# A change to a kernel

A Trainium2 kernel in raw Bass. Each change is traced through the code before it is run; then its result is given, and at the end why.

## The inputs

From the reference program:

~~~python
D_MODEL = 2048
BATCH = 1
SEQ = 256
DEPTH = 1
ATT_HEAD_DIM = 128
ATT_HEADS_PER_GROUP = 8
DILATION_GROUPS = ((128, 1), (512, 4), (2048, 16))
N_ATT_GROUPS = len(DILATION_GROUPS)
ATT_GROUP_WIDTH = ATT_HEADS_PER_GROUP * ATT_HEAD_DIM
ROPE_DIM = ATT_HEAD_DIM // 4
ROPE_THETA = 500000.0
ATT_BLOCK = 128
RET_HEADS = 8
RET_QK_DIM = D_MODEL // 16
RET_V_DIM = 2 * RET_QK_DIM
RET_CHUNK = 128
RET_ROT_BASE = 10000.0
N_EXPERT_GROUPS = 4
EXPERTS_PER_GROUP = 8
N_EXPERTS = N_EXPERT_GROUPS * EXPERTS_PER_GROUP
TOP_K = 2
EXPERT_HIDDEN = D_MODEL // 4
MOE_BLOCK = 128
ALPHA = (2.0 * DEPTH) ** 0.25
BETA = (8.0 * DEPTH) ** -0.25
LN_EPS = 1e-5
NEG_INF = -1e30
IN_SPLITS = (N_ATT_GROUPS * ATT_GROUP_WIDTH,) * 3 + (RET_HEADS * RET_QK_DIM,) * 2 + (RET_HEADS * RET_V_DIM,) * 2 + (D_MODEL,) * 2
IN_WIDTH = sum(IN_SPLITS)
kernel_name = "hybrid_dilated_attn_retention_hmoe_deepnorm"
_drawn_inputs = setup_inputs
def setup_inputs(seed: int = 0) -> dict:
    key = jax.random.key(seed)
    ks = jax.random.split(key, 17)
    f32 = jnp.float32
    L, D = DEPTH, D_MODEL
    nrm = lambda k, shape, scale: jax.random.normal(k, shape, f32) * scale
    return {
        "x": nrm(ks[0], (BATCH, SEQ, D), 1.0),
        "positions": jnp.broadcast_to(jnp.arange(SEQ, dtype=jnp.int32), (BATCH, SEQ)),
        "w_in": nrm(ks[1], (L, D, IN_WIDTH), D ** -0.5),
        "w_branch_attn": nrm(ks[2], (L, ATT_GROUP_WIDTH, D), ATT_GROUP_WIDTH ** -0.5),
        "w_branch_ret": nrm(ks[3], (L, RET_HEADS * RET_V_DIM, D), (RET_HEADS * RET_V_DIM) ** -0.5),
        "w_out": nrm(ks[4], (L, D, D), BETA * D ** -0.5),
        "ln1_scale": 1.0 + nrm(ks[5], (L, D), 0.02),
        "ln1_bias": nrm(ks[6], (L, D), 0.02),
        "w_group_router": nrm(ks[7], (L, D, N_EXPERT_GROUPS), D ** -0.5),
        "b_group_router": nrm(ks[8], (L, N_EXPERT_GROUPS), 0.01),
        "w_expert_router": nrm(ks[9], (L, N_EXPERT_GROUPS, D, EXPERTS_PER_GROUP), D ** -0.5),
        "b_expert_router": nrm(ks[10], (L, N_EXPERT_GROUPS, EXPERTS_PER_GROUP), 0.01),
        "w_expert_gate": nrm(ks[11], (L, N_EXPERTS, D, EXPERT_HIDDEN), D ** -0.5),
        "w_expert_up": nrm(ks[12], (L, N_EXPERTS, D, EXPERT_HIDDEN), D ** -0.5),
        "w_expert_down": nrm(ks[13], (L, N_EXPERTS, EXPERT_HIDDEN, D), BETA * EXPERT_HIDDEN ** -0.5),
        "ln2_scale": 1.0 + nrm(ks[14], (L, D), 0.02),
        "ln2_bias": nrm(ks[15], (L, D), 0.02),
    }
def setup_inputs(seed=0):
    import zlib
    import numpy as np
    out = dict(_drawn_inputs(seed))
    spreads = {}
    factors = {'b_group_router': 18.636, 'b_expert_router': 8.0, 'ln2_scale': 7.768, 'ln2_bias': 7.664}
    for name, (base, spread) in spreads.items():
        noise = np.random.default_rng([zlib.crc32(name.encode()), seed]).standard_normal(out[name].shape)
        drawn = base * np.exp(spread * noise) if base else spread * noise
        out[name] = __import__('jax').numpy.asarray(drawn.astype(out[name].dtype))
    for name, factor in factors.items():
        out[name] = (out[name] * factor).astype(out[name].dtype)
    return out
~~~

## The kernel

This version passes the check below. Parts that the changes do not touch are left out, as marked.

~~~python
import math
from contextlib import ExitStack
import numpy as np
import concourse.bass as bass
from concourse import mybir
F32 = mybir.dt.float32
F32R = mybir.dt.float32r
I32 = mybir.dt.int32
ALU = mybir.AluOpType
ACT = mybir.ActivationFunctionType
AX_X = mybir.AxisListType.X
P = 128
SEQ = 256
TOK = SEQ // P
D = 2048
KD = D // P
CH = 512
DH = 128
GROUPS = ((128, 1), (512, 4), (2048, 16))
NG = len(GROUPS)
HEADS = 8
HH = HEADS // 2
RV = 256
ROT_A = 16
ROT_R = 64
AW = HEADS * DH
RW = HEADS * RV
NE, NGRP, EPG = 32, 4, 8
HID = 512
KH = HID // P
ROWS = 64
ASSIGN = SEQ * 2
MORE = ASSIGN // ROWS
ALPHA = 2.0 ** 0.25
LN_EPS = 1e-5
NEG = -1e30
Q_A, K_A, V_A = 0, NG * AW, 2 * NG * AW
Q_R = 3 * NG * AW
K_R = Q_R + AW
V_R = K_R + AW
G_R = V_R + RW
GATE_A = G_R + RW
GATE_B = GATE_A + D
CHUNKS = (
# ... lines 45 to 52 left out
NC = len(CHUNKS)
KT = 2
TPC = KD // KT
TILES = NC * TPC
RING = 4
ROTS = [c for c in range(NC) if CHUNKS[c][0] in ("qa", "ka", "qr", "kr")]
GRS = [c for c in range(NC) if CHUNKS[c][0] == "gr"]
NATS = sorted(ROTS + GRS)
PLAIN = [c for c in range(NC) if c not in NATS]
NP = len(PLAIN)
LAG = 2
READ = {c: TPC * c + TPC - 1 + LAG for c in range(NC)}
ATT_AT = [65, 84, 97, 110]
RET_AT = [121 + 6 * h for h in range(HH)]
TURNS = sorted([(READ[c] + 3 + 3 * t, "chunk", c, t) for c in ROTS for t in range(TOK)]
               + [(ATT_AT[h] + 13, "head", h, 0) for h in range(HH)])
NT = len(TURNS)
BR_TILES = (AW + RW) // P // KT
BR = 4 * BR_TILES
OUT = 4 * TPC
T2 = 2 * TILES
T3 = T2 + BR
T4 = T3 + OUT
KQ = 4
QS = KD // KQ
WR_LOADS = QS * (1 + NGRP) + 4
EARLY_AT = (20, 25, 30)
EARLY_SLOTS = (4, 5, 9)
KEYS = NG * P + NG * SEQ
C_MASK, C_ID = 0, KEYS
C_TRI = C_ID + P
C_INV = C_TRI + P
NI = ROT_A + ROT_R
C_QS = C_INV + NI
C_KS = C_QS + 2 * TOK * HH
C_END = C_KS + 2 * TOK * HH
R_IOTA = 0
R_U = R_IOTA + ASSIGN
R_ONE = R_U + P
R_E = R_ONE + P
R_P = R_E + NE
R_ROW = R_P + 1
R_ID = R_ROW + 1
R_END = R_ID + P
def constants():
    t = np.arange(P)
    first = np.zeros((P, C_END), np.float32)
    col = 0
    for tile in range(TOK):
        q = tile * P + t[:, None]
# ... lines 103 to 130 left out
def build(nc, x, positions, w_in, w_branch_attn, w_branch_ret, w_out, ln1_scale, ln1_bias,
          w_group_router, b_group_router, w_expert_router, b_expert_router, w_expert_gate,
          w_expert_up, w_expert_down, ln2_scale, ln2_bias, consts, route_consts, out):
    KB = 1024
    base = (nc.sbuf_base + 63) // 64 * 64
    def at(name, kb, shape, dtype=F32):
        return nc.alloc_sbuf_tensor_at(name, [P, *shape], dtype, offset=base + int(kb * KB) // 32 * 32)
    ctx = ExitStack()
    arena = ctx.enter_context(nc.sbuf_tensor("arena", [P, nc.sbuf_bytes_remaining // 4 - 8], F32))
    del arena
    XH = at("XH", 0, [KD, SEQ], F32R)
    XL = at("XL", 16, [KD, SEQ], F32R)
    RAW = at("RAW", 32, [RING, KT, CH])
    WH = at("WH", 48, [RING, KT, CH], F32R)
    WL = at("WL", 64, [RING, KT, CH], F32R)
    GT = at("GT", 80, [2, 2, TOK, 2 * CH])
    QT = at("QT", 96, [NG, HH, SEQ])
    KTT = at("KTT", 108, [NG, HH, SEQ])
    VA = at("VA", 120, [NG, TOK, CH])
    QRT = at("QRT", 132, [HH, SEQ])
    KRT = at("KRT", 136, [HH, SEQ])
    VR = at("VR", 140, [2, TOK, CH])
    GR = at("GR", 148, [2, TOK, CH])
    OT = at("OT", 156, [HEADS, SEQ])
    RT = at("RT", 164, [2 * HEADS, SEQ])
    NAT = at("NAT", 180, [TOK, CH])
    TH = at("TH", 184, [TOK, CH])
    SM = at("SM", 188, [KEYS])
    PT = at("PT", 192.5, [KEYS])
    ST = at("ST", 188, [NG * P])
    RN = at("RN", 192.5, [TOK, RV])
    CST = at("CST", 197, [C_END])
    ON = at("ON", 203.2, [TOK, DH])
    COS_A = at("COS_A", 204.2, [TOK, 2 * ROT_A])
    SIN_A = at("SIN_A", 204.45, [TOK, 2 * ROT_A])
    COS_R = at("COS_R", 204.7, [TOK, 2 * ROT_R])
    SIN_R = at("SIN_R", 205.7, [TOK, 2 * ROT_R])
    MX = at("MX", 206.7, [TOK])
    NM = at("NM", 206.75, [TOK])
    SUM = at("SUM", 206.8, [TOK])
    RS = at("RS", 206.85, [TOK])
    EPS = at("EPS", 207.75, [TOK])
    BST = at("BST", 206.9, [TOK, 6])
    MV = at("MV", 206.95, [TOK, 2])
    VE = at("VE", 207.0, [TOK])
    RSTD = at("RSTD", 207.05, [TOK])
    HALFN = at("HALFN", 207.1, [TOK])
    XN = at("XN", 96, [TOK, D])
    POSI = at("POSI", 132, [TOK], I32)
    POSF = at("POSF", 132.1, [TOK])
    ANG = at("ANG", 133, [TOK, NI])
    TURN = at("TURN", 134, [2, TOK, NI])
    RED = at("RED", 136, [2, TOK, NI])
    TRIG = at("TRIG", 138, [2, TOK, NI])
    RH = at("RH", 0, [2 * HEADS, SEQ], F32R)
    RL = at("RL", 16, [2 * HEADS, SEQ], F32R)
    OH = at("OH", 132, [HEADS, SEQ], F32R)
    OL = at("OL", 140, [HEADS, SEQ], F32R)
    MT = at("MT", 164, [KD, SEQ])
    MH = at("MH", 0, [KD, SEQ], F32R)
    ML = at("ML", 16, [KD, SEQ], F32R)
    Z = at("Z", 180, [TOK, D])
    XC = at("XC", 176, [TOK, CH])
    W = at("W", 80, [12, 4 * CH])
    X1T = at("X1T", 0, [KD, SEQ])
    ZH = at("ZH", 36, [TOK, D], F32R)
    ZL = at("ZL", 52, [TOK, D], F32R)
    XT = at("XT", 0, [KD, ASSIGN + ROWS])
    RC = at("RC", 196, [R_END])
    WR = at("WR", 199.75, [KD, NGRP + NE])
    LSB = at("LSB", 202.05, [2, KD])
    BR_B = at("BR_B", 202.2, [NGRP + NE])
    SEL = at("SEL", 72, [TOK, ASSIGN], F32R)
    SELF = at("SELF", 68, [TOK, ASSIGN])
# ... lines 205 to 208 left out
    NHF = at("NHF", 202.75, [TOK])
    NMR = at("NMR", 202.82, [TOK])
    LTS = at("LTS", 76, [SEQ])
    LOG = at("LOG", 77, [TOK, NGRP + NE])
    small_kb = [202.88]
    def small(name, shape, dtype=F32):
        t = at(name, small_kb[0], shape, dtype)
        small_kb[0] += max(4, int(np.prod(shape)) * 4 + 31) // 32 * 32 / KB + 32 / KB
        assert small_kb[0] < 207.7
        return t
    G4 = small("G4", [TOK, NGRP])
    GMX = small("GMX", [TOK])
    GSUM = small("GSUM", [TOK])
    GOH = small("GOH", [TOK, NGRP])
    GIX = small("GIX", [TOK])
# ... lines 224 to 226 left out
    PICK = small("PICK", [2, TOK, NE])
    V1 = small("V1", [TOK])
    V2 = small("V2", [TOK])
    IX = small("IX", [2, TOK])
    WT = small("WT", [2, TOK])
    A = small("A", [2, TOK, NE])
    LATER = at("LATER", 78, [2, TOK, NE])
    AC = small("AC", [TOK, NE])
    CUM = small("CUM", [TOK, NE])
    NS = small("NS", [NE])
    PA = small("PA", [NE])
    PB = small("PB", [NE])
    START = small("START", [NE])
    NOV = small("NOV", [NE])
    OVS = small("OVS", [NE])
    OVE = small("OVE", [NE])
    RANK = small("RANK", [TOK, NE])
    XPOS = small("XPOS", [2, TOK])
    YPOS = small("YPOS", [2, TOK])
    BLK = small("BLK", [TOK, NE])
    VAL = small("VAL", [4])
    ITAB = small("ITAB", [2 * MORE + 1 + NE], I32)
    XE = at("XE", 36, [KD, ROWS])
    TG = at("TG", 40, [HID])
    SG = at("SG", 42, [HID])
    HB = at("HB", 44, [HID])
    HT = at("HT", 46, [KH, ROWS])
    YH = at("YH", 48, [2 * CH], F32R)
    YL = at("YL", 72, [2 * CH], F32R)
# ... lines 256 to 259 left out
    DIAG = at("DIAG", 68, [2, 2 * TOK, P])
    HIT = at("HIT", 68, [2, SEQ])
    HITW = at("HITW", 70, [2, SEQ])
    GS = at("GS", 76, [SEQ], F32R)
    YPR = at("YPR", 176, [2 * SEQ])
    WTR = at("WTR", 178, [2 * SEQ])
# ... lines 266 to 269 left out
    PBASE = at("PBASE", 78.8, [1])
    WROW = at("WROW", 78.9, [1])
    PS = ctx.enter_context(nc.psum_tensor("PS", [P, 8, CH], F32))
    S0, S1, S2, TB = 4, 5, 6, 7
    PL = 2 * P
    PST, PNS = 0, NE
    def sem(name):
        return ctx.enter_context(nc.semaphore(name))
# ... lines 278 to 295 left out
    m_high, m_low = sem("m_high"), sem("m_low")
    rc_landed, wr_landed, ln_stats, ln_rstd, nmr_ready, zn_dve, zn_act = (
        sem("rc_landed"), sem("wr_landed"), sem("ln_stats"), sem("ln_rstd"), sem("nmr_ready"),
        sem("zn_dve"), sem("zn_act"))
    z_high, z_low, z_turned, x1_act, x1_dve, logits, lt_read, lt_turned = (
        sem("z_high"), sem("z_low"), sem("z_turned"), sem("x1_act"), sem("x1_dve"), sem("logits"),
# ... lines 302 to 306 left out
        sem("g_max"), sem("g_exp"), sem("v_diff"), sem("v_exp"), sem("assigned"), sem("counted"),
        sem("val_ready"), sem("row_done"), sem("table_ready"))
    sel_ready, xt_sums, xt_stored, pad_done = sem("sel_ready"), sem("xt_sums"), sem("xt_stored"), sem("pad_done")
    w_landed = [sem(f"w_landed{c}") for c in range(12)]
    w_used, xe_ready, tanh_done, h_ready, h_turned, ht_ready = (
        sem("w_used"), sem("xe_ready"), sem("tanh_done"), sem("h_ready"),
        sem("h_turned"), sem("ht_ready"))
    y_act, y_dve, g_ready, spread, added = (sem("y_act"), sem("y_dve"), sem("g_ready"),
# ... lines 315 to 323 left out
    w_o_k = w_out.rearrange("l (k p) n -> p (l k) n", p=P)
    gate_w = w_expert_gate.rearrange("l e (j p k) h -> p (l e) j (k h)", p=P, k=KQ)
    up_w = w_expert_up.rearrange("l e (j p k) h -> p (l e) j (k h)", p=P, k=KQ)
    down_w = w_expert_down.rearrange("l e (k p) d -> p (l e) k d", p=P)
    def channels(row, k):
        return row.rearrange("p (j c k) -> p j k c", j=QS, k=KQ)[:, k // KQ, k % KQ]
    def turn_index(kind, a, t=0):
        return next(n for n, (_, kd, b, u) in enumerate(TURNS) if (kd, b, u) == (kind, a, t))
    def load_tile(eng, tile, i, src):
        eng.wait_ge(lo_done, tile + 1)
        eng.dma_start(RAW[:, i % RING], src).then_inc(raw_landed[i % RING], 16)
    def split_high(act, tile, i, turn):
        act.wait_ge(raw_landed[i % RING], (turn + i // RING) * 16 + 16)
        act.wait_ge(tile_used, tile + 1)
        act.activation(WH[:, i % RING], RAW[:, i % RING], ACT.Copy).then_inc(hi_done, 1)
    def split_low(dve, tile, i):
        dve.wait_ge(hi_done, tile + 1)
        dve.tensor_tensor(WL[:, i % RING], RAW[:, i % RING], WH[:, i % RING].bitcast(F32),
                          ALU.subtract).then_inc(lo_done, 1)
    def multiply_tile(pe, tile, i, high, low, k0, bank, first, last):
        pe.wait_ge(lo_done, tile + RING + 1)
        for j in range(KT):
            for t in range(TOK):
                hs, ls = (s[:, k0 + j, t * P:(t + 1) * P] for s in (high, low))
                wh, wl = WH[:, i % RING, j], WL[:, i % RING, j]
                end = last and j == KT - 1
                pe.matmul(PS[:, bank + t], hs, wh, start=first and j == 0, stop=False)
                pe.matmul(PS[:, bank + t], hs, wl, start=False, stop=False)
                mm = pe.matmul(PS[:, bank + t], ls, wh, start=False, stop=end)
        mm.then_inc(tile_used, 1)
        return mm
    block = ctx.enter_context(nc.Block())
    @block.sync
    def _(sp):
# ... lines 358 to 360 left out
        for q in range(4):
            sp.dma_start(XN[:, :, q * CH:(q + 1) * CH], x_rows[:, :, q * CH:(q + 1) * CH]).then_inc(x_landed[q], 16)
        sp.sem_inc(lo_done, RING)
        with sp.Fori(0, 2) as half:
            for c, (_, _, col, step) in enumerate(CHUNKS):
                for i in range(TPC):
                    load_tile(sp, half * TILES + c * TPC + i, i,
                              w_in_k[:, KT * i:KT * i + KT, bass.ds(half * step + col, CH)])
        def load_slot(item, expert, c):
            sp.wait_ge(w_used, item * 12 + c + 1)
            if c < 2 * QS:
                src = (gate_w, up_w)[c % 2]
                sp.dma_start(W[:, c], src[:, bass.ds(expert, 1), c // 2, :]
                             .rearrange("p e n -> p (e n)")).then_inc(w_landed[c], 16)
            else:
                sp.dma_start(W[:, c], down_w[:, bass.ds(expert, 1), c - 8, :]
                             .rearrange("p e d -> p (e d)")).then_inc(w_landed[c], 16)
        def load_expert(item, expert):
            for c in range(12):
                load_slot(item, expert, c)
        for n in range(BR):
            j, i = divmod(n, BR_TILES)
            src, k = (w_a_k, i) if i < AW // P // KT else (w_r_k, i - AW // P // KT)
            load_tile(sp, T2 + n, n, src[:, KT * k:KT * k + KT, j * CH:(j + 1) * CH])
            if n == 20:
                sp.wait_ge(b_low, 3 * HEADS)
            if n in EARLY_AT:
                load_slot(0, 0, EARLY_SLOTS[EARLY_AT.index(n)])
        late = [c for c in range(12) if c not in EARLY_SLOTS]
        for n in range(OUT):
            j, i = divmod(n, TPC)
            load_tile(sp, T3 + n, n, w_o_k[:, KT * i:KT * i + KT, j * CH:(j + 1) * CH])
# ... lines 393 to 398 left out
            if n == 9:
                sp.wait_ge(y_read, 8)
                sp.wait_ge(m_turned, 8)
                sp.dma_start(RC[:], route_consts).then_inc(rc_landed, 16)
                for j in range(QS):
                    ks = slice(KQ * j, KQ * j + KQ)
                    sp.dma_start(WR[:, ks, 0:NGRP],
                                 w_group_router.rearrange("l (j p k) g -> p (l j) k g", p=P, k=KQ)[:, j],
                                 allow_slow_non_contiguous=True).then_inc(wr_landed, 16)
                    for g in range(NGRP):
                        sp.dma_start(WR[:, ks, NGRP + EPG * g:NGRP + EPG * g + EPG],
                                     w_expert_router[:, g].rearrange("l (j p k) e -> p (l j) k e", p=P, k=KQ)[:, j],
                                     allow_slow_non_contiguous=True).then_inc(wr_landed, 16)
                for m, v in enumerate((ln1_scale, ln1_bias)):
                    sp.dma_start(LSB[:, m].rearrange("p (j k) -> p j k", k=KQ),
                                 v.rearrange("l (j p k) -> p (l j) k", p=P, k=KQ),
                                 allow_slow_non_contiguous=True).then_inc(wr_landed, 16)
                sp.dma_start(BR_B[:, 0:NGRP], b_group_router.broadcast_to((P, NGRP))).then_inc(wr_landed, 16)
                sp.dma_start(BR_B[:, NGRP:NGRP + NE], b_expert_router.rearrange("l g e -> l (g e)")
                             .broadcast_to((P, NE))).then_inc(wr_landed, 16)
            if n >= 10 and n % 2 == 0 and (n - 10) // 2 < len(late):
                load_slot(0, 0, late[(n - 10) // 2])
        sp.wait_ge(tile_used, T4 + RING)
        sp.dma_start(S1B[:], ln1_scale.broadcast_to((P, D))).then_inc(s1_landed, 16)
        sp.dma_start(B1B[:], ln1_bias.broadcast_to((P, D))).then_inc(s1_landed, 16)
# ... lines 424 to 430 left out
        with sp.If(n_more > 0):
            with sp.Fori(0, MORE) as i:
                with sp.If(i < n_more):
                    expert = sp.value_load(ITAB[0:1, bass.ds(i, 1)], min_val=0, max_val=NE - 1)
                    load_expert(i + NE, expert)
        for n in range(2 * TOK):
            sp.wait_ge(rows_done, n + 1)
# ... lines 438 to 440 left out
    @block.tensor
    def _(pe):
        ident = CST[:, C_ID:C_ID + P]
        pe.sem_inc(w_used, 12)
        pe.wait_ge(c_landed, 16)
        for b in range(8):
            if b % 2 == 0:
# ... lines 448 to 454 left out
        def chunk_read(half, c):
            if c in NATS:
                pe.wait_ge(nat_ready, half * len(NATS) + NATS.index(c) + 1)
            else:
                pe.wait_ge(sums_read, half * NP + PLAIN.index(c) + 2)
        def att_scores(half, h):
            pe.wait_ge(turn_read, half * NT + turn_index("chunk", 2 * NG - 1, 1) + 2)
            if h:
                pe.wait_ge(o_norm, half * HH + h)
            for t in range(TOK):
                n = (t + 1) * P
                for g in range(NG):
                    dst = PS[:, S0, g * P:g * P + n] if t == 0 else (
                        PS[:, S1:S2 + 1].rearrange("p b n -> p (b n)")[:, g * n:(g + 1) * n])
                    mm = pe.matmul(dst, QT[:, g, h, t * P:(t + 1) * P], KTT[:, g, h, 0:n],
                                   start=True, stop=True)
            mm.then_inc(scored, 1)
        def att_turn(half, h):
            pe.wait_ge(exped, half * HH + h + 1)
            for n in range(9):
                bank, col = (S0, n) if n < 3 else (S1 + (n - 3) // 4, (n - 3) % 4)
                mm = pe.transpose(PS[:, bank, col * P:(col + 1) * P], SM[:, n * P:(n + 1) * P], ident)
            mm.then_inc(p_turned, 1)
        def att_values(half, h):
            pe.wait_ge(pt_act, half * HH + h + 1)
            pe.wait_ge(pt_dve, half * HH + h + 1)
            chunk_read(half, 3 * NG - 1)
            for t in range(TOK):
                terms = [(g, k) for g in range(NG) for k in range(t + 1)]
                for n, (g, k) in enumerate(terms):
                    blk = g if t == 0 else 3 + 2 * g + k
                    mm = pe.matmul(PS[:, S0, t * P:(t + 1) * P], PT[:, blk * P:(blk + 1) * P],
                                   VA[:, g, k, h * DH:(h + 1) * DH],
                                   start=n == 0, stop=n == len(terms) - 1)
            mm.then_inc(o_done, 1)
        def ret_scores(half, h):
            pe.wait_ge(turn_read, half * NT + turn_index("chunk", 3 * NG + 1, 1) + 2)
            if h == 0:
                pe.wait_ge(o_norm, half * HH + HH)
            else:
                pe.wait_ge(r_masked, half * HH + h)
            pe.matmul(PS[:, S0, 0:SEQ], KRT[:, h, 0:P], QRT[:, h, :], start=True, stop=True)
            pe.matmul(PS[:, S0, SEQ:SEQ + P], KRT[:, h, P:SEQ], QRT[:, h, P:SEQ], start=True,
                      stop=True).then_inc(r_scored, 1)
        def ret_values(half, h):
            pe.wait_ge(r_masked, half * HH + h + 1)
            chunk_read(half, 3 * NG + 3)
            if h:
                pe.wait_ge(r_norm, half * HH + h)
            for t in range(TOK):
                for k in range(t + 1):
                    c0 = t * P if k == 0 else SEQ
                    mm = pe.matmul(PS[:, S1, t * RV:(t + 1) * RV], ST[:, c0:c0 + P],
                                   VR[:, h // 2, k, (h % 2) * RV:(h % 2 + 1) * RV],
                                   start=k == 0, stop=k == t)
            mm.then_inc(r_done, 1)
        def ret_turn(half, h):
            pe.wait_ge(r_norm, half * HH + h + 1)
            if h:
                pe.wait_ge(r_read, half * HH + h)
            for f in range(2):
                for t in range(TOK):
                    mm = pe.transpose(PS[:, S2, f * SEQ + t * P:f * SEQ + (t + 1) * P],
                                      RN[:, t, f * P:(f + 1) * P], ident)
            mm.then_inc(r_turned, 1)
        def turn(half, n, kind, a, t):
            pe.wait_ge(turn_read, half * NT + n + 1)
            if kind == "chunk":
                pe.wait_ge(rotated, half * len(ROTS) + ROTS.index(a) + 1)
                for h in range(HH):
                    mm = pe.transpose(PS[:, TB, h * P:(h + 1) * P], NAT[:, t, h * DH:(h + 1) * DH], ident)
            else:
                pe.wait_ge(o_norm, half * HH + a + 1)
                for u in range(TOK):
                    mm = pe.transpose(PS[:, TB, u * P:(u + 1) * P], ON[:, u], ident)
            mm.then_inc(turned, 1)
# ... lines 531 to 556 left out
        def turn_merged(j, t):
            pe.wait_ge(m_ready, j + 1)
            if j:
                pe.wait_ge(m_read, TOK * (j - 1) + t + 1)
            for b in range(4):
                mm = pe.transpose(PS[:, S0 + t, b * P:(b + 1) * P], NAT[:, t, b * P:(b + 1) * P], ident)
            mm.then_inc(m_turned, 1)
# ... lines 564 to 580 left out
        for n in range(OUT):
# ... lines 582 to 588 left out
            if j == 0:
                pe.wait_ge(m_low, KT * i + KT)
            if i == 0 and j >= 2:
                pe.wait_ge(z_done, j - 1)
            mm = multiply_tile(pe, T3 + n, n, MH, ML, KT * i, 2 * (j % 2), i == 0, i == TPC - 1)
        rid = RC[:, R_ID:R_ID + P]
        upper, ones = RC[:, R_U:R_U + P], RC[:, R_ONE:R_ONE + P]
        NR = NGRP + NE
        pe.wait_ge(rc_landed, 16)
        pe.wait_ge(wr_landed, 16 * WR_LOADS)
        def logits_of(b):
            pe.wait_ge(x1_dve if b % 2 else x1_act, b // 2 + 1)
            for j in range(2):
                mm = pe.matmul(PS[64 * j:64 * j + NR, 0, 0:SEQ], WR[:, 2 * b + j], X1T[:, 2 * b + j],
                               start=b == 0, stop=b == 7)
            return mm
        for b in range(8):
            pe.wait_ge(zn_dve, b // 2 + 1)
            pe.wait_ge(zn_act, b // 2 + 1)
            for k in (2 * b, 2 * b + 1):
                for t in range(TOK):
                    c0 = (k % 2) * SEQ + t * P
# ... lines 611 to 631 left out
        def sort_rows(k):
            bank = 2 + k % 6
            if k >= 6:
                pe.wait_ge(xt_stored, k - 5)
            elif bank == 7:
                pe.wait_ge(counts_read, 1)
            for t in range(TOK):
                if k == 0:
                    pe.wait_ge(sel_ready, t + 1)
                    pe.wait_ge(z_low, t + 1)
                for part in (ZH, ZL):
                    mm = pe.matmul(PS[:, bank], channels(part[:, t], k), SEL[:, t],
                                   start=t == 0 and part is ZH, stop=t == 1 and part is ZL)
            mm.then_inc(xt_sums, 1)
        def gate_up(item, q, rows):
            for m in range(2):
                pe.wait_ge(w_landed[2 * q + m], item * 16 + 16)
            for j in range(KQ):
                k = KQ * q + j
                for m in range(2):
                    mm = pe.matmul(PS[m * ROWS:(m + 1) * ROWS, 0], rows[:, k, 0:ROWS],
                                   W[:, 2 * q + m, j * HID:(j + 1) * HID], start=k == 0, stop=k == KD - 1)
            mm.then_inc(w_used, 2)
        def after_gate_up(item):
            pe.wait_ge(table_ready, 1)
            pe.wait_ge(h_ready, item + 1)
            for b in range(KH):
                mm = pe.transpose(PS[:, 1, b * ROWS:(b + 1) * ROWS], HB[0:ROWS, b * P:(b + 1) * P],
                                  RC[0:ROWS, R_ID:R_ID + ROWS])
            mm.then_inc(h_turned, 1)
            pe.wait_ge(ht_ready, item + 1)
            for b in range(KH):
                pe.wait_ge(w_landed[8 + b], item * 16 + 16)
                for n in range(2):
                    for m in range(2):
                        col = (2 * m + n) * CH
                        mm = pe.matmul(PS[m * ROWS:(m + 1) * ROWS, 2 + n], HT[:, b],
                                       W[:, 8 + b, col:col + CH], start=b == 0, stop=b == KH - 1)
                mm.then_inc(w_used, 1)
        def spread_rows(item):
            pe.wait_ge(g_ready, item + 1)
            for t in range(TOK):
                for n in range(2):
                    pe.wait_ge(added, item * 4 + (2 * t + n + 1))
                    for part, y, ready in ((0, YH, y_act), (1, YL, y_dve)):
                        if t == 0:
                            pe.wait_ge(ready, item * 2 + (n + 1))
                        for m in range(2):
                            mm = pe.matmul(PS[:, 4 + 2 * n + m], GS[m * ROWS:(m + 1) * ROWS, t * P:(t + 1) * P],
                                           y[m * ROWS:(m + 1) * ROWS, n * CH:(n + 1) * CH],
                                           start=part == 0, stop=part == 1)
                    mm.then_inc(spread, 1)
        for c in range(9):
            if c < 8:
                sort_rows(2 * c)
                sort_rows(2 * c + 1)
            if c >= 2 and c % 2 == 0:
                pe.wait_ge(xt_stored, 2 * c)
                gate_up(0, c // 2 - 1, XT)
            if c in (5, 6):
                pe.wait_ge(diag_ready, 1)
                if c == 6:
# ... lines 694 to 703 left out
        after_gate_up(0)
        def expert(item):
            pe.wait_ge(xe_ready, item + 1)
            for q in range(QS):
                gate_up(item, q, XE)
            spread_rows(item - 1)
            after_gate_up(item)
        with pe.Fori(1, NE) as e:
            expert(e)
        n_more = pe.value_load(ITAB[0:1, 2 * MORE:2 * MORE + 1], min_val=0, max_val=MORE)
        with pe.If(n_more > 0):
# ... lines 715 to 719 left out
    def _(act):
# ... lines 721 to 729 left out
        def read_chunk(half, c):
# ... lines 731 to 733 left out
            if c in NATS:
# ... lines 735 to 737 left out
                elif before:
                    act.wait_ge(g_used, half * len(GRS) + GRS.index(before[-1]) + 1)
                if kind == "gr":
                    act.activation(TH[:], src, ACT.Tanh, scale=0.5)
# ... lines 742 to 750 left out
        def read_turn(half, n, kind, a, t):
            act.wait_ge(turned, half * NT + n + 1)
            if kind == "head":
                dst = OT[:, bass.ds(half * HH + a, 1)].rearrange("p o n -> p (o n)")
                src = PS[:, TB, 0:SEQ]
            else:
                kd, g, _, _ = CHUNKS[a]
                buf = {"qa": QT[:, g], "ka": KTT[:, g], "qr": QRT, "kr": KRT}[kd]
                dst = buf[:, :, t * P:(t + 1) * P]
                src = PS[:, TB].rearrange("p (h n) -> p h n", h=HH)
            act.activation(dst, src, ACT.Copy).then_inc(turn_read, 1)
        def att_exp(half, h):
            act.wait_ge(masked, half * HH + h + 1)
            act.activation(SM[:, 0:NG * P], SM[:, 0:NG * P], ACT.Exp, bias=NM[:, 0:1],
                           accum_out=SUM[:, 0:1])
            act.activation(SM[:, NG * P:KEYS], SM[:, NG * P:KEYS], ACT.Exp, bias=NM[:, 1:2],
                           accum_out=SUM[:, 1:2]).then_inc(exped, 1)
        def att_pt(half, h):
            act.wait_ge(p_turned, half * HH + h + 1)
            act.activation(PT[:, NG * P:KEYS], PS[:, S1:S2 + 1].rearrange("p b n -> p (b n)")[:, 0:NG * SEQ],
                           ACT.Copy).then_inc(pt_act, 1)
        def ret_read(half, h):
            act.wait_ge(r_turned, half * HH + h + 1)
            act.activation(RT[:, bass.ds(half * (2 * HH) + 2 * h, 2)].rearrange("p f n -> p (f n)"), PS[:, S2],
                           ACT.Copy).then_inc(r_read, 1)
# ... lines 776 to 795 left out
        def read_merged(j, t):
            act.wait_ge(m_turned, TOK * j + t + 1)
            act.activation(MT[:, 4 * j:4 * j + 4, t * P:(t + 1) * P],
                           PS[:, S0 + t].rearrange("p (b n) -> p b n", b=4),
                           ACT.Copy, scale=0.5).then_inc(m_read, 1)
# ... lines 801 to 824 left out
        for j in range(4):
            cols = slice(j * CH, (j + 1) * CH)
            act.activation(Z[:, 1, cols], Z[:, 1, cols], ACT.Identity, bias=NMR[:, 1:2],
                           scale=RSTD1[:, 1:2]).then_inc(zn_act, 1)
        act.wait_ge(wr_landed, 16 * WR_LOADS)
        for b in range(0, 8, 2):
# ... lines 831 to 834 left out
            mm.then_inc(x1_act, 1)
        act.wait_ge(zn_dve, 4)
        act.wait_ge(zn_act, 4)
        for t in range(TOK):
            act.activation(ZH[:, t], Z[:, t], ACT.Copy).then_inc(z_high, 1)
# ... lines 840 to 846 left out
        for k in range(KD):
            act.wait_ge(xt_sums, k + 1)
            if k == 6:
                act.wait_ge(scaled, 1)
            act.activation(XT[:, k, 0:ASSIGN], PS[:, 2 + k % 6], ACT.Identity, bias=LSB[:, 1, k:k + 1],
                           scale=LSB[:, 0, k:k + 1]).then_inc(xt_stored, 1)
        def expert(item):
            act.wait_ge(w_used, item * 12 + 12 + 8)
            act.activation(TG[0:ROWS], PS[0:ROWS, 0], ACT.Tanh, scale=0.5).then_inc(tanh_done, 1)
            act.wait_ge(h_turned, item + 1)
            act.activation(HT[:].rearrange("p b n -> p (b n)"), PS[:, 1, 0:KH * ROWS],
                           ACT.Copy).then_inc(ht_ready, 1)
            act.wait_ge(w_used, item * 12 + 12 + 12)
            act.wait_ge(g_ready, item + 1)
            for n in range(2):
                act.activation(YH[:, n * CH:(n + 1) * CH], PS[:, 2 + n], ACT.Copy,
                               scale=WROW[:, 0:1]).then_inc(y_act, 1)
        with act.Fori(0, NE) as e:
            expert(e)
        n_more = act.value_load(ITAB[0:1, 2 * MORE:2 * MORE + 1], min_val=0, max_val=MORE)
        with act.If(n_more > 0):
            with act.Fori(0, MORE) as i:
                with act.If(i < n_more):
                    expert(i + NE)
    @block.vector
    def _(dve):
# ... lines 873 to 911 left out
        def rotate(half, c):
            kind = CHUNKS[c][0]
            dve.wait_ge(nat_ready, half * len(NATS) + NATS.index(c) + 1)
            cos, sin, n = (COS_A, SIN_A, ROT_A) if kind in ("qa", "ka") else (COS_R, SIN_R, ROT_R)
            nat = NAT[:].rearrange("p t (h d) -> p t h d", h=HH)
            tmp = TH[:].rearrange("p t (h d) -> p t h d", h=HH)
            def rows(tab, a, b):
                return tab[:, :, None, a:b].broadcast_to((P, TOK, HH, b - a))
# ... lines 920 to 932 left out
        def gate_rows(half, c):
            dve.wait_ge(nat_ready, half * len(NATS) + NATS.index(c) + 1)
            dve.scalar_tensor_tensor(GR[:, CHUNKS[c][1]], TH[:], 1.0, NAT[:], ALU.add,
                                     ALU.mult).then_inc(g_used, 1)
        def att_mask(half, h):
            dve.wait_ge(scored, half * HH + h + 1)
            dve.memset(NM[:], 0.0)
            n = NG * P
            for t, (a, b, src) in enumerate((
                    (0, n, PS[:, S0, 0:n]),
                    (n, KEYS, PS[:, S1:S2 + 1].rearrange("p b n -> p (b n)")[:, 0:KEYS - n]))):
                dve.tensor_tensor_reduce(SM[:, a:b], src, CST[:, C_MASK + a:C_MASK + b], DH ** -0.5, -3e38,
                                         ALU.add, ALU.max, MX[:, t:t + 1])
            dve.drain()
            dve.tensor_scalar(NM[:], MX[:], -1.0, None, ALU.mult).then_inc(masked, 1)
        def att_pt(half, h):
            dve.wait_ge(p_turned, half * HH + h + 1)
            dve.tensor_copy(PT[:, 0:NG * P], PS[:, S0, 0:NG * P]).then_inc(pt_dve, 1)
            dve.reciprocal(RS[:], SUM[:])
        def att_norm(half, h):
            dve.wait_ge(o_done, half * HH + h + 1)
            for t in range(TOK):
                last = dve.tensor_scalar(ON[:, t], PS[:, S0, t * P:(t + 1) * P], RS[:, t:t + 1], None, ALU.mult)
            last.then_inc(o_norm, 1)
        def ret_mask(half, h):
            dve.wait_ge(r_scored, half * HH + h + 1)
            tri = CST[:, C_TRI:C_TRI + P]
            dve.tensor_tensor(ST[:, 0:P], PS[:, S0, 0:P], tri, ALU.mult)
            dve.tensor_copy(ST[:, P:SEQ], PS[:, S0, P:SEQ])
            dve.tensor_tensor(ST[:, SEQ:SEQ + P], PS[:, S0, SEQ:SEQ + P], tri, ALU.mult).then_inc(r_masked, 1)
        def ret_norm(half, h):
# ... lines 964 to 974 left out
            dve.drain()
            dve.wait_ge(g_used, half * len(GRS) + h // 2 + 1)
            dve.scalar_tensor_tensor(RN[:], RN[:], 0.5, GR[:, h // 2, :, (h % 2) * RV:(h % 2 + 1) * RV],
                                     ALU.mult, ALU.mult).then_inc(r_norm, 1)
# ... lines 979 to 996 left out
        def gate_a(j):
            dve.wait_ge(tile_used, T2 + BR_TILES * j + na + RING)
            g = GT[:, j // 2, 0, :, (j % 2) * CH:(j % 2 + 1) * CH]
            dve.scalar_tensor_tensor(TH[:], g, 1.0, PS[:, 0:2], ALU.add, ALU.mult).then_inc(y_read, 1)
        def gate_b(j):
            dve.wait_ge(tile_used, T2 + BR_TILES * (j + 1) + RING)
            if j:
                dve.wait_ge(m_turned, TOK * j)
            g = GT[:, j // 2, 1, :, (j % 2) * CH:(j % 2 + 1) * CH]
            dve.scalar_tensor_tensor(NAT[:], g, 1.0, PS[:, 2:4], ALU.add, ALU.mult).then_inc(y_read, 1)
            dve.drain()
            dve.tensor_tensor(NAT[:], NAT[:], TH[:], ALU.add).then_inc(m_ready, 1)
# ... lines 1009 to 1022 left out
        def residual(j):
            if j == 0:
                dve.wait_ge(m_turned, 8)
            dve.wait_ge(xc_landed, 16 * (j + 1))
            dve.wait_ge(tile_used, T3 + TPC * (j + 1) + RING)
            dve.scalar_tensor_tensor(Z[:, :, j * CH:(j + 1) * CH], XC[:], ALPHA,
                                     PS[:, 2 * (j % 2):2 * (j % 2) + 2], ALU.mult, ALU.add).then_inc(z_done, 1)
            dve.drain()
            for t in range(TOK):
                dve.bn_stats(BS1[:, t, j], Z[:, t, j * CH:(j + 1) * CH])
# ... lines 1033 to 1049 left out
        for j in range(4):
            cols = slice(j * CH, (j + 1) * CH)
            dve.tensor_scalar(Z[:, 0, cols], Z[:, 0, cols], MV1[:, 0, 0:1], RSTD1[:, 0:1], ALU.subtract,
                              ALU.mult).then_inc(zn_dve, 1)
        dve.wait_ge(rc_landed, 16)
        dve.wait_ge(wr_landed, 16 * WR_LOADS)
# ... lines 1056 to 1061 left out
        def low_half(t):
            dve.wait_ge(z_high, t + 1)
            dve.tensor_tensor(ZL[:, t], Z[:, t], ZH[:, t].bitcast(F32), ALU.subtract).then_inc(z_low, 1)
        low_half(0)
        dve.wait_ge(lt_turned, 1)
        def over(col, n):
            return col[:, :, None].broadcast_to((P, TOK, n))
        def row(c0, n):
            return RC[:, c0:c0 + n][:, None, :].broadcast_to((P, TOK, n))
        def first_max(vals, n, top, index, tmp):
            dve.tensor_reduce(top, vals, AX_X, ALU.max)
            dve.drain()
            dve.tensor_tensor(tmp, vals, over(top, n), ALU.is_lt)
            dve.drain()
            dve.scalar_tensor_tensor(tmp, tmp, float(n), row(R_E, n), ALU.mult, ALU.add)
            dve.drain()
            dve.tensor_reduce(index, tmp, AX_X, ALU.min)
            dve.drain()
        NR = NGRP + NE
# ... lines 1081 to 1113 left out
        def pick(dst, src):
            for n in range(2):
                dve.tensor_tensor(PICK[:, n], src, A[:, n], ALU.mult)
            dve.drain()
            dve.tensor_reduce(dst[:].rearrange("p n t -> p (n t)"),
                              PICK[:].rearrange("p n t e -> p (n t) e"), AX_X, ALU.add)
            dve.drain()
# ... lines 1121 to 1150 left out
        def over_tiles(v):
            return v[:, None, :].broadcast_to((P, TOK, NE))
# ... lines 1153 to 1208 left out
        dve.tensor_reduce(VAL[:, 2:3], NOV[:], AX_X, ALU.add).then_inc(val_ready, 1)
        dve.memset(XT[:, :, ASSIGN:ASSIGN + ROWS], 0.0).then_inc(pad_done, 1)
        for f, rows in enumerate((YPR, WTR)):
            dve.wait_ge(row_sums, f + 1)
# ... lines 1213 to 1217 left out
        dve.tensor_scalar(PBASE[:], RC[:, R_ROW:R_ROW + 1], float(-ROWS), None, ALU.add)
        def expert(item, first=False):
            dve.wait_ge(tanh_done, item + 1)
            dve.scalar_tensor_tensor(SG[0:ROWS], TG[0:ROWS], 1.0, PS[0:ROWS, 0], ALU.add, ALU.mult)
            dve.drain()
            dve.scalar_tensor_tensor(HB[0:ROWS], SG[0:ROWS], 0.5, PS[ROWS:2 * ROWS, 0], ALU.mult,
                                     ALU.mult).then_inc(h_ready, 1)
            if not first:
                add_rows(item - 1)
            dve.drain()
            dve.tensor_scalar(PBASE[:], PBASE[:], float(ROWS), None, ALU.add)
            dve.drain()
            dve.tensor_scalar(HIT[:].rearrange("p n t -> p (n t)"), YPR[:], PBASE[:, 0:1], None, ALU.is_equal)
            dve.drain()
            dve.tensor_tensor(HITW[:].rearrange("p n t -> p (n t)"), HIT[:].rearrange("p n t -> p (n t)"),
                              WTR[:], ALU.mult)
            dve.drain()
            dve.tensor_reduce(WROW[:], HITW[:].rearrange("p n t -> p (n t)"), AX_X, ALU.add)
            dve.drain()
            dve.tensor_tensor(GS[:], HIT[:, 0], HIT[:, 1], ALU.add).then_inc(g_ready, 1)
            for n in range(2):
                dve.wait_ge(y_act, item * 2 + (n + 1))
                dve.scalar_tensor_tensor(YL[:, n * CH:(n + 1) * CH], PS[:, 2 + n], WROW[:, 0:1],
                                         YH[:, n * CH:(n + 1) * CH].bitcast(F32), ALU.mult,
                                         ALU.subtract).then_inc(y_dve, 1)
        def add_rows(item, tiles=range(TOK)):
            for t in tiles:
                for n in range(2):
                    dve.wait_ge(spread, item * 4 + (2 * t + n + 1))
                    z = Z[:, t].rearrange("p (m n c) -> p n m c", m=2, n=2)[:, n]
                    dve.tensor_tensor(z, PS[:, 4 + 2 * n:6 + 2 * n], z, ALU.add).then_inc(added, 1)
        dve.sem_inc(added, 2)
        expert(0, first=True)
# ... lines 1251 to 1278 left out
    def _(pool):
        pool.memset(EPS[:], LN_EPS)
        pool.drain()
        def rstd(var, tmp, dst, half_neg, wait, value, done):
            pool.wait_ge(wait, value)
            pool.tensor_tensor(tmp, var, EPS[:, 0:tmp.shape[1]], ALU.add)
            pool.drain()
            pool.tensor_tensor(dst, tmp, half_neg, ALU.pow).then_inc(done, 1)
        with pool.Fori(0, 2) as half:
            for h in range(HH):
                rstd(MV[:, :, 1], VE[:], RSTD[:], HALFN[:], r_stats, half * HH + h + 1, r_rstd)
        rstd(MV1[:, :, 1], VE1[:], RSTD1[:], NHF[:], ln_stats, 1, ln_rstd)
        def take(item, row):
            pool.tensor_copy(XE[:], XT[:, :, bass.ds(row, ROWS)]).then_inc(xe_ready, 1)
        pool.wait_ge(table_ready, 1)
        pool.wait_ge(pad_done, 1)
        pool.wait_ge(xt_stored, KD)
        pool.sem_inc(xe_ready, 1)
        with pool.Fori(1, NE) as e:
            row = pool.value_load(ITAB[0:1, bass.ds(e + (2 * MORE + 1), 1)], min_val=0, max_val=ASSIGN)
            pool.wait_ge(w_used, e * 12 + 8)
            take(e, row)
        n_more = pool.value_load(ITAB[0:1, 2 * MORE:2 * MORE + 1], min_val=0, max_val=MORE)
        with pool.If(n_more > 0):
            with pool.Fori(0, MORE) as i:
                with pool.If(i < n_more):
                    row = pool.value_load(ITAB[0:1, bass.ds(i + MORE, 1)], min_val=0, max_val=ASSIGN)
                    pool.wait_ge(w_used, i * 12 + NE * 12 + 8)
                    take(i + NE, row)
        for t in range(TOK):
            rstd(MV2[:, t:t + 1, 1], VE2[:, t:t + 1], RSTD2[:, t:t + 1], NHF[:, t:t + 1], c_stats, t + 1, c_rstd)
    ctx.close()
_INS = ["x", "positions", "w_in", "w_branch_attn", "w_branch_ret", "w_out", "ln1_scale", "ln1_bias",
        "w_group_router", "b_group_router", "w_expert_router", "b_expert_router", "w_expert_gate",
        "w_expert_up", "w_expert_down", "ln2_scale", "ln2_bias"]
def kernel(**inputs):
    import numpy as _np
# ... lines 1316 to 1322 left out
    for name, a in both:
        arrays[f"in_{name}_dram"] = a
        args.append(nc.dram_tensor(f"in_{name}_dram", a.shape, _mybir.dt.from_np(a.dtype), kind="ExternalInput").ap())
    args.append(nc.dram_tensor("out_dram", (1, SEQ, D), _mybir.dt.float32, kind="ExternalOutput").ap())
# ... lines 1327 to 1330 left out
~~~

## The check

Each version is built for the chip and then run in the instruction-level simulator with its race detector on. The run must end, and the outputs must be finite and agree with the reference within bounds. A version can fail by a data race, a semaphore race, a deadlock, NaN or inf, wrong values, a read of memory that it has not written, or a refusal by the build. The simulator fills memory that was never written with NaN and refuses most reads of bytes that still belong to an earlier tile.

## Change 1, to the kernel above

~~~diff
--- before.py
+++ after.py
@@ -73,11 +73,14 @@
 T2 = 2 * TILES
 T3 = T2 + BR
 T4 = T3 + OUT
-KQ = 4
+KQ = 8
+UNITS = 6
+GU = 4
+KB2 = KH // (UNITS - GU)
 QS = KD // KQ
 WR_LOADS = QS * (1 + NGRP) + 4
-EARLY_AT = (20, 25, 30)
-EARLY_SLOTS = (4, 5, 9)
+EARLY_AT = (25,)
+EARLY_SLOTS = (2,)
 KEYS = NG * P + NG * SEQ
 C_MASK, C_ID = 0, KEYS
 C_TRI = C_ID + P
@@ -191,7 +194,7 @@
     ML = at("ML", 16, [KD, SEQ], F32R)
     Z = at("Z", 180, [TOK, D])
     XC = at("XC", 176, [TOK, CH])
-    W = at("W", 80, [12, 4 * CH])
+    W = at("W", 80, [UNITS, 8 * CH])
     X1T = at("X1T", 0, [KD, SEQ])
     ZH = at("ZH", 36, [TOK, D], F32R)
     ZL = at("ZL", 52, [TOK, D], F32R)
@@ -307,7 +310,7 @@
         sem("g_max"), sem("g_exp"), sem("v_diff"), sem("v_exp"), sem("assigned"), sem("counted"),
         sem("val_ready"), sem("row_done"), sem("table_ready"))
     sel_ready, xt_sums, xt_stored, pad_done = sem("sel_ready"), sem("xt_sums"), sem("xt_stored"), sem("pad_done")
-    w_landed = [sem(f"w_landed{c}") for c in range(12)]
+    w_landed = [sem(f"w_landed{c}") for c in range(UNITS)]
     w_used, xe_ready, tanh_done, h_ready, h_turned, ht_ready = (
         sem("w_used"), sem("xe_ready"), sem("tanh_done"), sem("h_ready"),
         sem("h_turned"), sem("ht_ready"))
@@ -324,7 +327,7 @@
     w_o_k = w_out.rearrange("l (k p) n -> p (l k) n", p=P)
     gate_w = w_expert_gate.rearrange("l e (j p k) h -> p (l e) j (k h)", p=P, k=KQ)
     up_w = w_expert_up.rearrange("l e (j p k) h -> p (l e) j (k h)", p=P, k=KQ)
-    down_w = w_expert_down.rearrange("l e (k p) d -> p (l e) k d", p=P)
+    down_w = w_expert_down.rearrange("l e (p u b) d -> p (l e) u (b d)", u=UNITS - GU, b=KB2)
     def channels(row, k):
         return row.rearrange("p (j c k) -> p j k c", j=QS, k=KQ)[:, k // KQ, k % KQ]
     def turn_index(kind, a, t=0):
@@ -367,16 +370,16 @@
                     load_tile(sp, half * TILES + c * TPC + i, i,
                               w_in_k[:, KT * i:KT * i + KT, bass.ds(half * step + col, CH)])
         def load_slot(item, expert, c):
-            sp.wait_ge(w_used, item * 12 + c + 1)
-            if c < 2 * QS:
+            sp.wait_ge(w_used, item * UNITS + c + 1)
+            if c < GU:
                 src = (gate_w, up_w)[c % 2]
                 sp.dma_start(W[:, c], src[:, bass.ds(expert, 1), c // 2, :]
                              .rearrange("p e n -> p (e n)")).then_inc(w_landed[c], 16)
             else:
-                sp.dma_start(W[:, c], down_w[:, bass.ds(expert, 1), c - 8, :]
+                sp.dma_start(W[:, c], down_w[:, bass.ds(expert, 1), c - GU, :]
                              .rearrange("p e d -> p (e d)")).then_inc(w_landed[c], 16)
         def load_expert(item, expert):
-            for c in range(12):
+            for c in range(UNITS):
                 load_slot(item, expert, c)
         for n in range(BR):
             j, i = divmod(n, BR_TILES)
@@ -386,7 +389,7 @@
                 sp.wait_ge(b_low, 3 * HEADS)
             if n in EARLY_AT:
                 load_slot(0, 0, EARLY_SLOTS[EARLY_AT.index(n)])
-        late = [c for c in range(12) if c not in EARLY_SLOTS]
+        late = [c for c in range(UNITS) if c not in EARLY_SLOTS]
         for n in range(OUT):
             j, i = divmod(n, TPC)
             load_tile(sp, T3 + n, n, w_o_k[:, KT * i:KT * i + KT, j * CH:(j + 1) * CH])
@@ -416,8 +419,8 @@
                 sp.dma_start(BR_B[:, 0:NGRP], b_group_router.broadcast_to((P, NGRP))).then_inc(wr_landed, 16)
                 sp.dma_start(BR_B[:, NGRP:NGRP + NE], b_expert_router.rearrange("l g e -> l (g e)")
                              .broadcast_to((P, NE))).then_inc(wr_landed, 16)
-            if n >= 10 and n % 2 == 0 and (n - 10) // 2 < len(late):
-                load_slot(0, 0, late[(n - 10) // 2])
+            if n >= 10 and n % 4 == 2 and (n - 10) // 4 < len(late):
+                load_slot(0, 0, late[(n - 10) // 4])
         sp.wait_ge(tile_used, T4 + RING)
         sp.dma_start(S1B[:], ln1_scale.broadcast_to((P, D))).then_inc(s1_landed, 16)
         sp.dma_start(B1B[:], ln1_bias.broadcast_to((P, D))).then_inc(s1_landed, 16)
@@ -441,7 +444,7 @@
     @block.tensor
     def _(pe):
         ident = CST[:, C_ID:C_ID + P]
-        pe.sem_inc(w_used, 12)
+        pe.sem_inc(w_used, UNITS)
         pe.wait_ge(c_landed, 16)
         for b in range(8):
             if b % 2 == 0:
@@ -656,18 +659,22 @@
             pe.wait_ge(table_ready, 1)
             pe.wait_ge(h_ready, item + 1)
             for b in range(KH):
-                mm = pe.transpose(PS[:, 1, b * ROWS:(b + 1) * ROWS], HB[0:ROWS, b * P:(b + 1) * P],
+                mm = pe.transpose(PS[:, 1, b * ROWS:(b + 1) * ROWS],
+                                  HB[0:ROWS].rearrange("p (c b) -> p b c", b=KH)[:, b],
                                   RC[0:ROWS, R_ID:R_ID + ROWS])
             mm.then_inc(h_turned, 1)
             pe.wait_ge(ht_ready, item + 1)
             for b in range(KH):
-                pe.wait_ge(w_landed[8 + b], item * 16 + 16)
+                if b % KB2 == 0:
+                    pe.wait_ge(w_landed[GU + b // KB2], item * 16 + 16)
                 for n in range(2):
                     for m in range(2):
-                        col = (2 * m + n) * CH
+                        col = (b % KB2) * D + (2 * m + n) * CH
                         mm = pe.matmul(PS[m * ROWS:(m + 1) * ROWS, 2 + n], HT[:, b],
-                                       W[:, 8 + b, col:col + CH], start=b == 0, stop=b == KH - 1)
-                mm.then_inc(w_used, 1)
+                                       W[:, GU + b // KB2, col:col + CH], start=b == 0,
+                                       stop=b == KH - 1)
+                if b % KB2 == KB2 - 1:
+                    mm.then_inc(w_used, 1)
         def spread_rows(item):
             pe.wait_ge(g_ready, item + 1)
             for t in range(TOK):
@@ -685,9 +692,9 @@
             if c < 8:
                 sort_rows(2 * c)
                 sort_rows(2 * c + 1)
-            if c >= 2 and c % 2 == 0:
+            if c in (4, 8):
                 pe.wait_ge(xt_stored, 2 * c)
-                gate_up(0, c // 2 - 1, XT)
+                gate_up(0, c // 4 - 1, XT)
             if c in (5, 6):
                 pe.wait_ge(diag_ready, 1)
                 if c == 6:
@@ -851,12 +858,12 @@
             act.activation(XT[:, k, 0:ASSIGN], PS[:, 2 + k % 6], ACT.Identity, bias=LSB[:, 1, k:k + 1],
                            scale=LSB[:, 0, k:k + 1]).then_inc(xt_stored, 1)
         def expert(item):
-            act.wait_ge(w_used, item * 12 + 12 + 8)
+            act.wait_ge(w_used, item * UNITS + UNITS + GU)
             act.activation(TG[0:ROWS], PS[0:ROWS, 0], ACT.Tanh, scale=0.5).then_inc(tanh_done, 1)
             act.wait_ge(h_turned, item + 1)
             act.activation(HT[:].rearrange("p b n -> p (b n)"), PS[:, 1, 0:KH * ROWS],
                            ACT.Copy).then_inc(ht_ready, 1)
-            act.wait_ge(w_used, item * 12 + 12 + 12)
+            act.wait_ge(w_used, item * UNITS + 2 * UNITS)
             act.wait_ge(g_ready, item + 1)
             for n in range(2):
                 act.activation(YH[:, n * CH:(n + 1) * CH], PS[:, 2 + n], ACT.Copy,
@@ -1296,14 +1303,14 @@
         pool.sem_inc(xe_ready, 1)
         with pool.Fori(1, NE) as e:
             row = pool.value_load(ITAB[0:1, bass.ds(e + (2 * MORE + 1), 1)], min_val=0, max_val=ASSIGN)
-            pool.wait_ge(w_used, e * 12 + 8)
+            pool.wait_ge(w_used, e * UNITS + GU)
             take(e, row)
         n_more = pool.value_load(ITAB[0:1, 2 * MORE:2 * MORE + 1], min_val=0, max_val=MORE)
         with pool.If(n_more > 0):
             with pool.Fori(0, MORE) as i:
                 with pool.If(i < n_more):
                     row = pool.value_load(ITAB[0:1, bass.ds(i + MORE, 1)], min_val=0, max_val=ASSIGN)
-                    pool.wait_ge(w_used, i * 12 + NE * 12 + 8)
+                    pool.wait_ge(w_used, i * UNITS + NE * UNITS + GU)
                     take(i + NE, row)
         for t in range(TOK):
             rstd(MV2[:, t:t + 1, 1], VE2[:, t:t + 1], RSTD2[:, t:t + 1], NHF[:, t:t + 1], c_stats, t + 1, c_rstd)
~~~

### Trace

1. The hunks in order.
 - Constants: KQ 4→8, so QS 4→2; new UNITS=6, GU=4, KB2=4//2=2. WR_LOADS follows QS. EARLY_AT/EARLY_SLOTS shrink to (25,)/(2,).
 - W becomes [6, 4096] at 80 KB.
 - w_landed shrinks to 6 semaphores.
 - down_w gets a new view with rows (p u b).
 - load_slot and load_expert: w_used thresholds and slot split follow UNITS and GU.
 - `late` and the OUT schedule: every fourth n from 10.
 - PE's initial w_used is 6.
 - after_gate_up: strided HB read, new W indices, w_used every second b.
 - First expert: gate_up at c in (4, 8).
 - ACT and Pool: w_used thresholds.

2. W extent. Old: 12·2048·4 = 98304 bytes. New: 6·4096·4 = 98304 bytes. Both cover 80–176 KB, so Z at 180 and XC at 176 are untouched. New slots: 0 = 80–96, 1 = 96–112, 2 = 112–128, 3 = 128–144, 4 = 144–160, 5 = 160–176.

3. WR loads. WR_LOADS = 2·5+4 = 14. Issued: for j in 0,1 one group and four expert loads, giving 10, then two LSB and two BR_B, giving 14. The readers wait for `16 * WR_LOADS` = 224, the full total. `ks` is 0:8 then 8:16, covering WR's 16 rows. LSB viewed "p (j k)" is [128,2,8] and its source is [128,2,8]. The counts agree.

4. Channel order. `channels` splits 2048 as j=2, c=128, k=8, so row k holds channel (k//8)·1024 + c·8 + k%8. gate_w, up_w, WR and LSB use "(j p k)" with the same k, giving the same number with p for c. sort_rows passes `channels(part[:, t], k)`, so XT row k has that order. k=0 gives channels 0,8,…; k=9 gives 1024+8c+1; k=15 gives 1024+8c+7. W[:,2q+m] at j·512 holds row k=8q+j; j=7 ends at 4096, the slot's end. Whether the transposes in lines 611–631 call `channels` is not printed; no printed line contradicts it.

5. Does the down product pair the right hidden rows? The view gives hidden row p·4+u·2+b with p = 512/4 = 128; the pair (b d) is contiguous, 4096 elements. `HB[0:ROWS].rearrange("p (c b) -> p b c", b=KH)[:, b]` takes hidden c·4+b, so HT[:,b] at partition c holds hidden 4c+b. The matmul reads W[:, 4+b//2, (b%2)·2048+col], whose row is 4p+2(b//2)+b%2 = 4p+b. For b=0,1,2,3 the slots are 4,4,5,5 and offsets 0,2048,0,2048; the largest column end is 2048+3·512+512 = 4096. Every pair matches.

6. Is the strided transpose operand legal? It is [64,128] with step 4 along the free dimension; partitions still come from dim 0, as the Trainium skill's SBUF page requires. The output stays [128,64] in bank 1, columns b·64. All 512 HB columns are covered by four residues and all were written by the HB instruction before `h_ready`. The skill names no stride limit that this breaks for SBUF; the step fits the 16-bit field it describes.

7. w_used. PE starts it at 6. gate_up adds 2 for each of q=0,1; the down loop adds 1 after b=1 and after b=3: six per item. A reload of slot c for item waits `item * UNITS + c + 1`.
 - Item 1, slot 0 waits 7, met by 8 after q=0; slot 1 waits 8, the same point. Slots 2 and 3 wait 9 and 10, met by 10.
 - Slots 4 and 5 wait 11 and 12, met after b=1 and b=3, when their last matmuls are the increment carriers.
 - Item 31, slot 5 waits 192 = 6+31·6, the end of item 30.
 PE alone raises it, and the skill's TensorE page says matmuls complete in program order, so the values name unique points.

8. The other readers. ACT's tanh for item 0 waits 10 = 6+4, after both gate_up halves; item 31 waits 196 = 6+31·6+4. The Y read waits item·6+12: 12 for item 0, all down products done. Pool for e=1 waits 10, after item 0's gate_up; for e=31 it waits 190 = 6+30·6+4, so XE is free. For i=0 in the extra loop it waits 196, after item 31's gate_up. All land where the old thresholds landed.

9. w_landed. Each slot is loaded once per item and PE waits item·16+16. The next increment of a slot needs w_used from matmuls after that wait, so no two loads of a slot are in flight together. In down, the wait at b=0 serves b=1 and the wait at b=2 serves b=3.

10. Early load at BR n=25: slot 2 overwrites 112–128, holding the end of KTT and part of VA. The n=20 `sp.wait_ge(b_low, 3 * HEADS)` precedes it on the same queue; 24 splits are 8 of OT and 16 of RT, which follow the attention products that read KTT and VA. The old slots 4 and 5 used the same bytes, 5 at the same n. w_used 6 ≥ 3.

11. Late loads. `late` = [0,1,3,4,5]; n%4==2 from 10 gives n = 10,14,18,22,26, all below OUT=32. Which bytes are now overwritten sooner? 88–96 at n=10 not 12, 104–112 at 14 not 16, 136–144 at 18 not 20.
 - 80–96 is GT: all eight gate reads are behind `sp.wait_ge(y_read, 8)` at n=9.
 - 104–112 is QT and KTT, closed by b_low, and then GT's last part, whose gate reads are behind the same `y_read` wait.
 - 136–144 is OH and OL: gate_b(3) waits tile_used for all BR tiles, and its y_read is among those eight.
 - 144–160 at n=22 meets OL, GR and OT, used by then: OT was split before b_low reached 24.
 - 160–176 at n=26 overlaps MT (164–180). load_tile there waits lo_done T3+27, so tile T3+22 has been split low, so tile T3+18 has been multiplied; PE's j=0 tiles needed m_low up to 16, hence MT has been split. The load is later than the old n=24 for its first half.
 Buffers in the omitted allocation lines cannot be checked, though W's bytes as a whole did not grow.

12. First expert. At c=4 sort_rows 0..9 are issued and PE waits xt_stored 8; gate_up(0,0) reads rows 0..7. At c=8 it waits 16 and gate_up(0,1) reads 8..15. Can the c=4 wait deadlock, given ACT waits `scaled` at k=6? The old condition also held at c=4 with 2·c = 8, so no earlier demand is placed on ACT; the removed waits at c=2 and 6 only loosen PE. Banks: sort_rows keeps its own `xt_stored, k - 5` wait, so the removed waits protected nothing there. Bank 0's group opens at c=4, later than the old c=2, and closes at c=8; the old group also spanned c=5 and 6. start=k==0 and stop=k==15 each occur once per m, and m=0 and m=1 write partitions 0–63 and 64–127, different quadrants of the bank.

13. Weighing. No printed place fails. The riskiest new access is the strided HB transpose with the (p u b) down view, closed by 4p+2(b//2)+b%2 = 4p+b; next is the larger slot 5 over MT, closed by the lo_done wait at n=26. The residual doubt is omitted code that fixes the old layout or the factor 12. The forecast is a pass.

Verdict before the run: it passes the check (chance of passing: 91 in 100).

### Result

The version failed with a data race.

~~~text
RaceCondition: Single-core race (core 0)
READ(Z_100) without proper synchronization with prior op WRITE(Z_100) which is DVE instruction #715, but this READ is only synchronized with DVE instructions through #714.
Prior Instruction I-9052 : DVE TensorScalarPtr out=[dt.float32@Z_100_set+512:[[4096, 128], [1, 512]]] in=[dt.float32@Z_100_set+512:[[4096, 128], [1, 512]], dt.float32@MV1_114_set:[[4, 128], [1, 1]], dt.float32@RSTD1_116_set:[[2, 128], [1, 1]]] op0=AluOpType.subtract reverse0=False op1=AluOpType.mult reverse1=False apply_transpose=False is_tensor_scalar_addr=False is_scalar_tensor_tensor=False is_tensor_tensor_scan=False negate_second_output=False  update:S[zn_dve]++1
Current Instruction I-5620 :  PE Matmult wait:S[zn_act]>=1 out=[dt.float32@PS_set:[[4096, 128], [1, 128]]] in=[dt.float32@RC_107_set+802:[[930, 128], [1, 128]], dt.float32@Z_100_set:[[4096, 128], [8, 128]]] start_tensor_calc=True stop_tensor_calc=True is_transpose=True tile_size=(128, 128) tile_position=(0, 0) 
~~~

## Trying a fix

The message has DVE write `Z[:, 0, 512:1024]` (I-9052, DVE #715, the increment of `zn_dve`) while a PE transpose reads Z from offset 0, 128 elements at step 8, ordered only after DVE #714. The normalising loops raise `zn_dve` and `zn_act` once per 512 columns. With `KQ = 4`, row k read one such chunk, k // 4 = b // 2, so `b // 2 + 1` sufficed. `KQ = 8` makes `channels` span 1024 columns: k = 0 reads columns 0 to 1016, chunks 0 and 1, after one increment. Rows of j = k // 8 = b // 4 need chunks 2j and 2j + 1, hence counts of 2 * (b // 4) + 2. ACT's half, t = 1, has the same slip. Both waits at the head of PE's loop are mended; later readers wait for all four.

~~~diff
--- before.py
+++ after.py
@@ -607,6 +607,6 @@
             return mm
         for b in range(8):
-            pe.wait_ge(zn_dve, b // 2 + 1)
-            pe.wait_ge(zn_act, b // 2 + 1)
+            pe.wait_ge(zn_dve, 2 * (b // 4) + 2)
+            pe.wait_ge(zn_act, 2 * (b // 4) + 2)
             for k in (2 * b, 2 * b + 1):
                 for t in range(TOK):
~~~

For b = 0 to 3 both waits ask for 2, and for b = 4 to 7 for 4, which covers the 1024 columns each transpose reads. Four is the total each loop raises, and neither printed loop waits for PE between its increments, so no deadlock should follow. What remains is a second fault hidden by the first: likely places are left-out lines that fix the old channel order or slot layout. Chance of passing: 88 in 100.

The patched version passed the check.

The run confirms that the two recounted waits remove the race and that no second fault hid behind it in the simulator; the patched version was not run on a chip. The patch cures the fault: every row waits until the second of the two chunks it reads is normalised, and nothing of the change is given up. The `zn_act` line was not tested alone, so the run does not prove its need separately.

## Why change 1 failed

The rule that decides the case rests on the architecture page of the Trainium skill: engines run in parallel and meet only through semaphores, so where, as here, nothing else orders the read after the writes, its wait must count every increment whose data the read touches. Before the change the old count was exact, because all of a row's columns lay in one normalised chunk of 512 columns. A chip may therefore transpose columns not yet normalised (not run).

The trace in hindsight. Step 4 stopped short, though what it says is true. It worked out the new order correctly, "channel (k//8)·1024 + c·8 + k%8", but used it only to match weights with rows. It then set the transposes aside as not printed and said that no printed line contradicts it.

The waits stood in print: `pe.wait_ge(zn_dve, b // 2 + 1)`, followed by `for k in (2 * b, 2 * b + 1)`. No step tested that count against the 1024-column span of a row. It was one short for b = 0, 1, 4 and 5 and enough for the other four.

The missing operand could be inferred. `logits_of` multiplies `WR[:, 2 * b + j]` by `X1T[:, 2 * b + j]`, and `WR` is loaded in "(j p k)" order, so `X1T` must be in the `channels` order.

Step 13's "No printed place fails" is false, since these two waits are printed. The recounted slot bytes, `w_used` thresholds and load times of steps 2 and 7 to 11 hold, and the patched version passes with them unchanged.

To carry over. When a change widens or moves the column span that a strided view reads, as `KQ` does in `channels`, recount every wait whose threshold counts chunks of that buffer, including waits in code the diff does not touch.
